# A change to a kernel

A Trainium2 kernel in raw Bass. Each change is traced through the code before it is run; then its result is given, and at the end why.

## The inputs

From the reference program:

~~~python
D_MODEL = 2048
BATCH = 1
SEQ = 512
DEPTH = 2
DEC_BATCH = 8
DEC_SEQ = 1
PAST_LEN = 2048
PAGE_SIZE = 128
N_EVEN = (DEPTH + 1) // 2
N_ODD = DEPTH // 2
BRANCH = D_MODEL // 2
HA = 4
DVA = BRANCH // HA
DKA = DVA // 2
GLA_RANK = 16
GLA_TAU = 16.0
GLA_CHUNK = 64
HB = 4
DVB = BRANCH // HB
DKB = DVB // 2
RET_CHUNK = 128
ROPE_BASE = 10000.0
HC = 8
DC = BRANCH // HC
SB_BLOCK = 128
SB_OFFSET_NEAR = 4.0
SB_OFFSET_FAR = 10.0
DG = 8
DGC = BRANCH // DG
D_CHUNK = 128
RMS_EPS = 1e-6
EVEN_SIZES = (HA * DKA, HA * DKA, HA * DVA, GLA_RANK, HA * DVA, HB * DKB, HB * DKB, HB * DVB, HB * DVB)
ODD_SIZES = (HC * DC, HC * DC, HC * DC, HC * DC, BRANCH, BRANCH, BRANCH)
W_EVEN = HA * DVA + HB * DVB
W_ODD = HC * DC + BRANCH
kernel_name = 'hybrid_gla_retnet_stickbreak_chunkmlp_step'
~~~

The reference program's inputs, by name, type and shape:

~~~text
x_prompt: float32 [1, 512, 2048]
x_sample: float32 [8, 1, 2048]
state_gla: float32 [1, 8, 4, 128, 256]
state_ret: float32 [1, 8, 4, 128, 256]
cache_k: float32 [1, 160, 128, 8, 128]
cache_v: float32 [1, 160, 128, 8, 128]
page_table: int32 [8, 16]
c_prompt: float32 [1, 2048]
c_sample: float32 [8, 2048]
e_norm_g: float32 [1, 2048]
e_w_ada: float32 [1, 2048, 6144]
e_b_ada: float32 [1, 6144]
e_w_in: float32 [1, 2048, 6160]
e_w_a2: float32 [1, 16, 512]
e_b_a: float32 [1, 512]
e_gla_norm_g: float32 [1, 1024]
e_ret_norm_g: float32 [1, 1024]
e_w_out: float32 [1, 2048, 2048]
o_norm_g: float32 [1, 2048]
o_w_ada: float32 [1, 2048, 6144]
o_b_ada: float32 [1, 6144]
o_w_in: float32 [1, 2048, 7168]
o_q_norm_g: float32 [1, 128]
o_k_norm_g: float32 [1, 128]
o_sb_offset: float32 [1, 8]
o_v_norm_g: float32 [1, 1024]
o_w_s: float32 [1, 8, 128, 128]
o_b_s: float32 [1, 8, 128]
o_w_out: float32 [1, 2048, 2048]
~~~

## The kernel

This version passes the check below. Parts that the changes do not touch are left out, as marked.

~~~python
from contextlib import ExitStack
import numpy as np
import concourse.bass as bass
from concourse import mybir
F32 = mybir.dt.float32
F32R = mybir.dt.float32r
I32 = mybir.dt.int32
ALU = mybir.AluOpType
ACT = mybir.ActivationFunctionType
P = 128
D = 2048
KC = D // P
# ... lines 13 to 22 left out
HC = 8
# ... lines 24 to 55 left out
def constants():
# ... lines 57 to 66 left out
        m, last = to_mid[:, n * CH], upto[:, n * CH + CH - 1]
# ... lines 68 to 74 left out
    pick = np.zeros((P, HC))
    for q in range(4):
        for e in range(2):
            pick[32 * q + 2 * q + e, 4 * e + q] = 1.0
    c["pick"] = pick
# ... lines 80 to 89 left out
    m, last = CH // 2, CH
# ... lines 91 to 97 left out
CHIP = ("ident", "cum_mid", "cum_small", "chunk_mask", "below", "from_key", "upto_t", "swap", "pick", "fold9")
def build(nc, a, o, cst):
    ctx = ExitStack()
    with ctx:
# ... lines 102 to 104 left out
        def s(name):
            if name not in sems:
                sems[name] = ctx.enter_context(nc.semaphore(name))
            return sems[name]
# ... lines 109 to 123 left out
        per_head = sb("per_head", [P, 3, HC])
# ... lines 125 to 145 left out
        S = region(2 * 256).rearrange("p (n d) -> p n d", n=2)
# ... lines 147 to 186 left out
        OS = region(64).rearrange("p (h b) -> p h b", h=HC)
        GS = region(64).rearrange("p (h b) -> p h b", h=HC)
# ... lines 189 to 191 left out
        orow = z[:, 0:256]
# ... lines 193 to 200 left out
        m3 = ctx.enter_context(nc.psum_tensor("m3", [P, 512], F32))
        M = [m012[:, 512 * n:512 * n + 512] for n in range(3)] + [m3[:, :]]
# ... lines 203 to 432 left out
        def _(pe):
            def mm(out, lhsT, rhs, start=True, stop=True):
                return pe.matmul(out, lhsT, rhs, start=start, stop=stop, skip_group_check=True)
# ... lines 436 to 443 left out
            def tile_unit(name, i, u, hh, par, stage, mix=None, turn_=None, part=(0, 8), half=None):
                b = unit_ready(name, i, u)
                turn_ = hh if turn_ is None else turn_
                for k in range(*part):
# ... lines 448 to 451 left out
                    for w, x in ((hi, act_hi), (hi, act_lo), (lo, act_hi)):
                        for h in range(2):
                            last = mm(pt[par][:, h, 0:HALF], w, x[:, c, HALF * h:HALF * h + HALF],
# ... lines 455 to 462 left out
            def mod_unit(name, i, u, k0, bank):
                sl, loaded = unit(name, i, u)
                pe.wait_ge(s(f"raw{sl}"), loaded)
                for k in range(2):
                    c = k0 + k
                    q = 32 * (c % 4)
                    last = mm(bank[q:q + 9, :], cond[:, c, :], raw[:, sl, 512 * k:512 * k + 512],
                              start=(c < 4), stop=(c >= 12))
                last.then_inc(s("pe_mod"), 1)
            def mod_fold(g, bank):
                pe.wait_ge(s("mod_row"), g + 1)
                for j in range(4):
                    last = mm(bank[:, 9 * j:9 * j + 9], mrow[:, P * j:P * j + P], cm["fold9"][:, :])
# ... lines 476 to 518 left out
            def feature_sum(src, big, small_, done):
                mm(big, ones[:, :], src[:, 0:T])
                mm(small_, ones[:, :], src[:, T:N]).then_inc(s(done), 1)
# ... lines 522 to 541 left out
            def decay_gates():
# ... lines 543 to 545 left out
                for t in range(3):
                    last = mm(M[t], ra_rows[:, P * t:P * t + P], wa2)
# ... lines 548 to 550 left out
                mm(M[0], ra_rows[:, 3 * P:4 * P], wa2)
                for h in range(HEADS):
                    last = mm(M[1][:, 8 * h:8 * h + 8], wa2[:, P * h:P * h + P], ra_rows[:, T:N])
                last.then_inc(s("la_x"), 1)
                yield
            def first0(i, gla):
# ... lines 557 to 572 left out
                if gla:
                    pe.wait_ge(s("lah"), i + 1)
                    for t in range(NT):
                        mm(M[0][:, P * t:P * t + P], lah[:, t, :], cm["cum_mid"][:, :])
                        last = mm(M[1][:, 6 * t:6 * t + 6], lah[:, t, :], cm["cum_small"][:, :])
                    last.then_inc(s("cum"), 1)
                else:
                    mm(M[0], cm["swap"][:, :], G[2][:, 0:T])
                    mm(M[1], cm["swap"][:, :], G[3][:, 0:T])
                    mm(M[2][:, 0:8], cm["swap"][:, :], G[2][:, T:N])
                    mm(M[2][:, 8:16], cm["swap"][:, :], G[3][:, T:N]).then_inc(s("swapped"), 1)
# ... lines 584 to 589 left out
                for t in range(NT):
                    last = mm(M[2][:, P * t:P * t + P], G[3][:, P * t:P * t + P], G[2][:, P * t:P * t + P])
# ... lines 592 to 595 left out
            def key_values(i, half):
# ... lines 597 to 599 left out
                    pe.wait_ge(s("ktok"), i + 1)
                for n in range(4 * half, 4 * half + 4):
                    r = CH * (n % 2)
                    last = mm(M[n % 2][:, 128 * (n % 4 - n % 2):128 * (n % 4 - n % 2) + 256],
                              ktok[r:r + CH, n // 2, :], vtok[r:r + CH, n // 2, :])
                last.then_inc(s("kv"), 1)
            def rest0(i):
                key_values(i, 1)
                yield
                pe.wait_ge(s("st_step"), i * 8 + 8)
                pe.wait_ge(s("sct"), i + 1)
                for e in range(2):
                    for q in range(4):
                        last = mm(M[2][32 * q:32 * q + 32, 256 * e:256 * e + 256], q32, st[:, 2 * q + e, :])
                last.then_inc(s("os"), 1)
                pe.wait_ge(s("s_step"), i * 8 + 8)
                pe.wait_ge(s("carry"), i * 7 + 7)
                for t in range(NT):
                    mm(M[t // 2][:, 256 * (t % 2):256 * (t % 2) + 256], sct[:, t, :], vtok[:, t, :],
                       start=(t % 2 == 0), stop=False)
                for n in range(1, NCH):
                    r, t = CH * (n % 2), n // 2
                    last = mm(M[t // 2][r:r + CH, 256 * (t % 2):256 * (t % 2) + 256], G[2][:, CH * n:CH * n + CH],
                              carry[:, n, :], start=False)
                last.then_inc(s("o"), 1)
                yield
                yield
                yield
                pe.wait_ge(s("o_n"), i + 1)
                for d in range(2):
                    for t in range(NT):
                        tr(M[d][:, P * t:P * t + P], rows[:, t, P * d:P * d + P])
                    for e in range(2):
                        last = mm(M[2][:, 8 * d + 4 * e:8 * d + 4 * e + 4], rows[:, 4 + e, P * d:P * d + P],
                                  cm["pick"][:, 4 * e:4 * e + 4])
                last.then_inc(s("o_t"), 1)
                yield
                yield
            def l0(i, mix, fine=()):
                walk("l0", i, L0_ORDER, i * 6 + T_L0, 1, group=i * 2 + 8, mix=mix, fine=fine)
                finish(mix)
            l0(0, passed(decay_gates(), first0(0, True)))
            with pe.Fori(1, HEADS) as i:
                l0(i, passed(rest0(i - 1), first0(i, True)))
            l0(HEADS, passed(rest0(HEADS - 1), first0(HEADS, False)))
            with pe.Fori(HEADS + 1, 2 * HEADS - 1) as i:
                l0(i, passed(rest0(i - 1), first0(i, False)))
            rest = rest0(2 * HEADS - 1)
            l0(2 * HEADS - 1, last_passed(rest0(2 * HEADS - 2), first0(2 * HEADS - 1, False), rest), FINE)
            for u, part in ((0, (0, 4)), (0, (4, 8)), (1, (0, 4)), (1, (4, 8)),
                            (2, (0, 6)), (3, (0, 6)), (2, (6, 8)), (3, (6, 8))):
                t, hh = OUT_FIRST[u]
                if hh == 0 and part[0] == 0:
                    pe.wait_ge(s("evac"), T_OUT0 + t - 1)
                tile_unit("out0", 0, u, hh, (T_OUT0 + t) % 2, 1 if t == 0 else None, part=part)
                if u == 0:
                    go_on(rest)
                if u == 1 and part[0] == 0:
                    finish(rest)
            with pe.Fori(1, 8) as j:
                walk("out0", j, OUT_ORDER, j * 2 + T_OUT0, T_OUT0 % 2)
            pe.wait_ge(s("x_sq"), 2)
            feature_sum(tmp[4], M[0], M[1][:, 0:8], "x_ss")
            def l1a_mix():
                for n in range(L1A_STEPS):
                    for r in range(4):
                        if n == Q_SUM[r]:
                            pe.wait_ge(s("q_sq"), r + 1)
                            for t in range(2):
                                mm(M[t], ones[:, :], tmp[t][:, 0:T])
                                last = mm(M[2][:, 8 * t:8 * t + 8], ones[:, :], tmp[t][:, T:N])
                            last.then_inc(s("q_ss"), 1)
                    if n == Q_SUM[3] + 2:
                        pe.wait_ge(s("q_col"), 1)
                        tr(M[1][0:64, 0:P], qcol).then_inc(s("q_t"), 1)
                    yield
            mix = l1a_mix()
            for j in range(4):
                walk("l1a", j, L1A_ORDER, j * 4 + T_L1A, T_L1A % 2, stage=2 if j == 0 else None, mix=mix)
            finish(mix)
            def pick(n):
                pe.wait_ge(s("orow"), n)
                for e in range(2):
                    last = mm(M[3][:, 384 + 4 * e:388 + 4 * e], orow[:, P * e:P * e + P],
                              cm["pick"][:, 4 * e:4 * e + 4])
                last.then_inc(s("picked"), 1)
            def value_pages(i, k):
                if k == 0:
                    pe.wait_ge(s("s_weight"), i + 1)
                for p in (2 * k, 2 * k + 1):
                    slot = value_slot(p)
                    pe.wait_ge(s(f"page{slot}"), value_loads(i, p) * 16)
                    for q in range(4):
                        last = mm(M[3][32 * q:32 * q + NB, 0:256], wv[:, 8 * p:8 * p + 8],
                                  pages[:, slot, 256 * q:256 * q + 256], start=(p == 0), stop=(p == NPAGE - 1))
                    last.then_inc(s("v_free"), 1)
# ... lines 696 to 708 stand in the diff
                    feature_sum(tmp[4], M[0], M[1][:, 0:8], "vd_ss")
                value_pages(i, 0)
                yield
                pe.wait_ge(s("k_sq"), i + 1)
                if first:
                    pe.wait_ge(s("rv"), 1)
                else:
                    pe.wait_ge(s("gated"), i)
                pe.wait_ge(s("ws_in"), i * 32 + 32)
                mm(M[0], ones[:, :], tmp[0][:, 0:T])
                mm(M[1][:, 0:8], ones[:, :], tmp[0][:, T:N])
                tr(M[2][:, 0:P], ws)
                pe.wait_ge(s("vn"), i + 1)
                tr(M[2][0:NB, P:2 * P], tmp[2][:, T:N]).then_inc(s("p0"), 1)
                value_pages(i, 1)
                yield
                pe.wait_ge(s("evac"), i * 5 + (T_L1B + 2))
                pe.wait_ge(s("kn"), i + 1)
                for t in range(NT):
                    tr(M[0][:, P * t:P * t + P], G[0][:, P * t:P * t + P])
                    tr(M[1][:, P * t:P * t + P], G[1][:, P * t:P * t + P])
                    last = tr(M[2][:, P * t:P * t + P], tmp[2][:, P * t:P * t + P])
                last.then_inc(s("p1"), 1)
                value_pages(i, 2)
                yield
                pe.wait_ge(s("tok_a"), i + 1)
                pe.wait_ge(s("tok_v"), i + 1)
                for b in range(NT):
                    mm(m012[:, SB_OFF[b]:SB_OFF[b] + T - P * b], G[0][:, P * b:P * b + P], tmp[1][:, P * b:T])
                tr(M[2][0:NB, 256:256 + P], G[0][:, T:N])
                tr(M[2][0:NB, 384:384 + P], G[1][:, T:N]).then_inc(s("z"), 1)
                value_pages(i, 3)
                yield
                value_pages(i, 4)
                yield
                value_pages(i, 5)
                pe.wait_ge(s("rest"), i + 1)
                for b in range(NT):
                    off = SB_OFF[b]
                    last = mm(m012[:, off:off + T - P * b], cm["from_key"][:, :], za[:, off:off + T - P * b],
                              start=True, stop=(b == 3))
                    for l in range(b + 1, NT):
                        last = mm(m012[:, off + P * (l - b):off + T - P * b], ones[:, :],
                                  za[:, SB_OFF[l]:SB_OFF[l] + T - P * l], start=False, stop=(l == 3))
                last.then_inc(s("between"), 1)
                yield
                value_pages(i, 6)
                yield
                value_pages(i, 7)
                pe.wait_ge(s("weight"), i + 1)
                for b in range(NT):
                    mm(M[0][:, P * b:T], vtok1[:, b, :], za[:, SB_OFF[b]:SB_OFF[b] + T - P * b],
                       start=(b == 0), stop=(b == 3))
                for t in range(NT):
                    mm(M[1][:, P * t:P * t + P], vntok[:, t, :], wst, start=True, stop=False)
                    last = mm(M[1][:, P * t:P * t + P], ones[0:1, :], brow[0:1, 0:P], start=False, stop=True)
                last.then_inc(s("oc"), 1)
                yield
            def l1b(i, odd):
                mix = mix1(i)
                walk("l1b", i, L1B_ORDER, i * 5 + T_L1B, (T_L1B + odd) % 2, mix=mix)
                finish(mix)
            l1b(0, 0)
            with pe.Fori(0, 3) as n:
                l1b(n * 2 + 1, 1)
                l1b(n * 2 + 2, 0)
            l1b(7, 1)
            def last_pick():
                pick(8)
                yield
            def transposed(j, t):
                pe.wait_ge(s("evac"), j * 2 + (T_OUT1 + t + 1))
                if not (isinstance(j, int) and j == 0):
                    pe.wait_ge(s("yo"), j * 2 + (t - 1))
                    pe.wait_ge(s("ys"), j * 2 + (t - 1))
                y = G[2 + t]
                for q in range(NT):
                    tr(M[t][:, P * q:P * q + P], y[:, P * q:P * q + P])
                tr(M[2 + t][0:NB, 0:P], y[:, T:N]).then_inc(s("y1_t"), 1)
            def turn(j, first):
                yield
                if not first:
                    transposed(j - 1, 1)
                yield
                yield
                transposed(j, 0)
                yield
            mix = turn(0, True)
            go_on(mix)
            for u, (t, hh) in enumerate(OUT1_FIRST):
                if u % 2 == 0:
                    pe.wait_ge(s("evac"), T_OUT1 + t - 1)
                tile_unit("out1", 0, u, hh, (1 + t) % 2, 3 if t == 0 else None, last_pick() if u == 0 else None, u % 2)
                go_on(mix)
            walk("out1", 1, OUT_ORDER, T_OUT1 + 2, 1, mix=turn(1, False))
            with pe.Fori(2, 8) as j:
# ... lines 805 to 807 left out
        def _(act):
# ... lines 809 to 1102 left out
            act.wait_ge(s("g1_clamp"), HC)
            sigmoid(pair_c).then_inc(s("g1_sig"), 1)
            act.wait_ge(s("pe_tile"), tile_no("out1", 0, 0))
            for c in TAKE1:
                if c == TAKE1[0]:
                    act.wait_ge(s("gated"), HC - 1)
                if c == KC - 1:
                    act.wait_ge(s("gated"), HC)
# ... lines 1111 to 1113 left out
            act.wait_ge(s("kv_out"), 64 * HC)
# ... lines 1115 to 1137 left out
        def _(dve):
# ... lines 1139 to 1461 left out
            dve.wait_ge(s("act_ready"), 32)
            evac_first(0, 2)
            lo("out0", 0, 4)
            evac_first(1, 3)
            lo("out0", 0, 5)
            add_squares(0, 0, True)
            step.straight()
            with dve.Fori(1, 8) as j:
                step.body(j, 1, 4)
                out0(j)
            step.end(7, 4)
            add_squares(7, 1, last=True)
            for part in range(4):
                norm(1, part)
            dve.wait_ge(s("act_ready"), 48)
            dve.wait_ge(s("x1_out"), 16)
            step(dve.memset(tmp[4], 0.0))
            step.straight()
            def gelu_arg(y, x):
                step(ts_(y, y, 0.044715, 1.0, ALU.mult, ALU.add))
                step(stt(y, y, GELU, x, ALU.mult, ALU.mult))
                return ts_(y, y, -40.0, None, ALU.max)
            def key_page(b, p, to):
                if p == 0:
                    dve.wait_ge(s("qb"), b * 16 + 16)
                slot = key_slot(p)
                dve.wait_ge(s(f"page{slot}"), b * 128 + 16 * (p // 2 + 1))
                for h in range(HC):
                    kpage = pages[:, slot, P * h:P * h + P]
                    last = dve.tensor_tensor_reduce(kpage, kpage, qb[:, P * h:P * h + P], 1.0, 0.0,
                                                    ALU.mult, ALU.add, to[:, 8 * p + h:8 * p + h + 1])
                last.then_inc(s("k_free"), 1)
            def key_pages(b, k, to):
                for p in (2 * k, 2 * k + 1):
                    key_page(b, p, to)
            def pair(r):
                return g23 if r % 2 else g01
            def value_gate(r, k):
                g = pair(r)
                if k == 0:
                    dve.wait_ge(s("vd_x2"), r + 1)
                    gelu_arg(pair_b, g).then_inc(s("vd_u"), 1)
                if k == 1:
                    dve.wait_ge(s("vd_sig"), r + 1)
                    tt(g, g, pair_b, ALU.mult).then_inc(s("vd_g"), 1)
                    dve.wait_ge(s("vd_g"), r + 1)
                    step(copy(wide[:, 2 * r + 8:2 * r + 10, :].rearrange("p c n -> p (c n)"), g))
                if k == 3:
                    dve.wait_ge(s("vd_g2"), r + 1)
                    step(tt(tmp[4], tmp[4], tmp[2], ALU.add))
                    tt(tmp[4], tmp[4], tmp[3], ALU.add).then_inc(s("vd_sq"), 1)
                    dve.wait_ge(s("vd_sq"), r + 1)
            def l1a_mix():
                for n in range(L1A_STEPS):
                    for r in range(4):
                        if n == Q_SUM[r] + 1:
                            dve.wait_ge(s("q_rs"), r + 1)
                            for t in range(2):
                                last = stt(wide[:, 2 * r + t, :], G[r % 2 * 2 + t], cols[:, C_QN:C_QN + 1], tmp[t],
                                           ALU.mult, ALU.mult)
                            step(last)
                        value_gate(r, n - V_AT[r])
                    if n == Q_SUM[3] + 1:
                        copy(qcol.rearrange("p (b h) -> p h b", b=NB), wide[:, 0:HC, T:N]).then_inc(s("q_col"), 1)
                    for p in range(NPAGE):
                        if n == KEYS0_AT[p]:
                            key_page(0, p, zs[0])
                    yield
            mix = l1a_mix()
            for j in range(4):
                walk("l1a", j, L1A_ORDER, lambda k, x: copy(halves(G[L1A_TO[k]]), x), T_L1A % 2, mix=mix)
            finish(mix)
            step.straight()
            def masks(x):
                for off in (0, 512, 896, 1024):
                    last = tt(x[:, off:off + P], x[:, off:off + P], cm["below"][:, :], ALU.mult)
                return last
            def rows_kept(n):
                dve.wait_ge(s("v_free"), n * 16)
                copy(orow, M[3][:, 0:256]).then_inc(s("orow"), 1)
            def rows_picked(n):
                dve.wait_ge(s("picked"), n)
                copy(OS[:, :, bass.ds(n - 1, 1)].rearrange("p (q e) b -> p e (q b)", e=2),
                     M[3][:, 384:384 + HC].rearrange("p (e q) -> p e q", e=2)).then_inc(s("mixed1"), 1)
            def gate(n):
                hd = n - 1
                dve.wait_ge(s("g1_sig"), n)
                tt(G[2], G[2], tmp[3], ALU.mult)
                step(tt(G[3], G[3], tmp[4], ALU.mult))
                step(tt(G[4], G[4], G[3], ALU.mult))
                step(ts_(tmp[2][:, T:N], tmp[2][:, T:N], per_head[:, 1, bass.ds(hd, 1)],
                         per_head[:, 2, bass.ds(hd, 1)], ALU.mult, ALU.add))
                to = wide[:, bass.ds(hd + 8, 1), :].rearrange("p c n -> p (c n)")
                copy(GS[:, bass.ds(hd, 1), :].rearrange("p c n -> p (c n)"), G[2][:, T:N])
                tt(to[:, T:N], G[4][:, T:N], tmp[2][:, T:N], ALU.mult)
                dve.wait_ge(s("oc"), n)
                tt(to[:, 0:T], G[4][:, 0:T], M[1], ALU.mult)
                tt(wide[:, bass.ds(hd, 1), 0:T].rearrange("p c n -> p (c n)"), G[2][:, 0:T], M[0], ALU.mult)\
                    .then_inc(s("gated"), 1)
            def mix1(i, odd, last=False):
                first = isinstance(i, int) and i == 0
                zi, zn = zs[odd], zs[1 - odd]
                def keys(at):
                    if at in KEYS_AT and not last:
                        key_pages(i + 1, KEYS_AT.index(at), zn)
                def v_normed():
                    stt(tmp[2], wide[:, bass.ds(i + 8, 1), :].rearrange("p c n -> p (c n)"),
                        cols[:, bass.ds(i + C_VN, 1)], G[5], ALU.mult, ALU.mult).then_inc(s("vn"), 1)
                zv = zi.rearrange("p (g h) -> p g h", h=HC)
                dve.wait_ge(s("k_free"), i * 16 + 16)
                step(stt(zv, zv, SCALE, per_head[:, 0:1, :].to_broadcast([P, NPAGE, HC]), ALU.mult, ALU.add))
                stt(zsa, zi, -1.0, zi, ALU.mult, ALU.max).then_inc(s("zs_abs"), 1)
                if first:
                    value_gate(3, 1)
# ... lines 1576 to 1583 stand in the diff
                tt(later[:, 0:112], zsa[:, 8:120], zsa[:, 16:128], ALU.add)
                step(copy(later[:, 112:120], zsa[:, 120:128]))
                for d in (2, 4):
                    step(tt(later[:, 0:120 - 8 * d], later[:, 0:120 - 8 * d], later[:, 8 * d:120], ALU.add))
                tt(later[:, 0:56], later[:, 0:56], later[:, 64:120], ALU.add).then_inc(s("s_later"), 1)
                keys(1)
                yield
                dve.wait_ge(s("s_sum"), i + 1)
                tt(zi, zi, M[3][:, 256:384], ALU.subtract).then_inc(s("s_lw"), 1)
                if first:
                    value_gate(3, 3)
                else:
                    gate(i)
# ... lines 1597 to 1602 stand in the diff
                yield
                if first:
                    dve.wait_ge(s("rv"), 1)
                    v_normed()
                else:
                    dve.wait_ge(s("kv_out"), i * 64)
                    dve.wait_ge(s("cv_out"), i * 16)
                dve.wait_ge(s("p0"), i + 1)
                tt(wst, M[2][:, 0:P], cm["upto_t"][:, :], ALU.mult)
                copy(srow[0:NB, 2 * P:3 * P], M[2][0:NB, P:2 * P])
                dve.wait_ge(s("k_rs"), i + 1)
                stt(G[0], G[0], cols[:, C_KN:C_KN + 1], tmp[0], ALU.mult, ALU.mult).then_inc(s("kn"), 1)
                keys(4)
                yield
                dve.wait_ge(s("p1"), i + 1)
                copy(vntok, M[2].rearrange("p (t d) -> p t d", t=NT)).then_inc(s("tok_v"), 1)
                keys(5)
                yield
                dve.wait_ge(s("z"), i + 1)
                step(ts_(z, m012[:, 0:SB_ALL], SCALE, per_head[:, 0, bass.ds(i, 1)], ALU.mult, ALU.add))
                step(masks(z))
# ... lines 1624 to 1633 stand in the diff
                gelu_arg(tmp[0], G[4]).then_inc(s("u_u"), 1)
                yield
                dve.wait_ge(s("between"), i + 1)
                tt(z, z, m012[:, 0:SB_ALL], ALU.subtract).then_inc(s("lw"), 1)
                keys(9)
                dve.wait_ge(s("w_e"), i + 1)
                masks(za).then_inc(s("weight"), 1)
                yield
                dve.wait_ge(s("u_sig"), i + 1)
                tt(G[4], G[4], tmp[0], ALU.mult)
                dve.wait_ge(s("evac"), i * 5 + (T_L1B + 5))
                ts_(tmp[3], G[2], -40.0, None, ALU.max)
                ts_(tmp[4], G[3], -40.0, None, ALU.max).then_inc(s("g1_clamp"), 1)
                keys(10)
                yield
            def l1b(i, odd, last=False):
                mix = mix1(i, odd, last)
                walk("l1b", i, L1B_ORDER, None, mix=mix)
                finish(mix)
            l1b(0, 0)
            step.straight()
            with dve.Fori(0, 3) as n:
                step.body(n, 0, 24)
                l1b(n * 2 + 1, 1)
                l1b(n * 2 + 2, 0)
            step.end(3, 24)
            l1b(7, 1, True)
            rows_kept(8)
            dve.wait_ge(s("pe_tile"), tile_no("out1", 0, 0))
            for n, c in enumerate(TAKE1):
                if n == 4:
                    gate(HC)
                if c == 0:
                    rows_picked(8)
                    dve.wait_ge(s("mixed1"), HC)
                    tt(wide[:, 0:HC, T:N], OS, GS, ALU.mult).then_inc(s("mixed1_all"), 1)
                take(3, c, n)
            step.straight()
            def row(j, t):
                dve.wait_ge(s("y1_t"), j * 2 + (t + 1))
                copy(yrow[:, bass.ds(j * 256 + P * t, P)], M[2 + t][0:NB, 0:P]).then_inc(s("ys"), 1)
            def rows_out(j, first):
                yield
                if not first:
                    row(j - 1, 1)
                yield
                yield
                row(j, 0)
                yield
            def out1(j, first=False, ahead=(0, 1)):
                def evac(k, x):
                    dve.wait_ge(s("evac"), j * 2 + (T_OUT1 + k))
                    if not first:
                        dve.wait_ge(s("y1_t"), j * 2 + (k - 1))
                    return residual(1, x, j, k, G[2 + k])
                mix = rows_out(j, first)
                walk("out1", j, OUT_ORDER, evac, 1, mix=mix, ahead=ahead)
            dve.wait_ge(s("act_ready"), 64)
            out1(0, True)
            step.straight()
            with dve.Fori(1, 7) as j:
                step.body(j, 1, 4)
                out1(j)
            step.end(6, 4)
            out1(7, ahead=())
            row(7, 1)
        def layer1_pages(pool):
            pool.wait_ge(s("ptab"), 16)
            pool.wait_ge(s("st_out"), 128)
            pool.wait_ge(s("s_out"), 128)
            ck = a["cache_k"][0].rearrange("n s h d -> n s (h d)")
            def key_page(b, p):
                first = isinstance(b, int) and b == 0
                page = pool.value_load(ptab[0:1, bass.ds(b * NPAGE + p, 1)], min_val=0, max_val=NPOOL - 1)
                if p >= 2 or not first:
                    pool.wait_ge(s("k_free"), b * 16 + (p - 1))
                    pool.sem_inc(s("pool_waited"), 1)
                pool.dma_start(pages[:, key_slot(p), :], ck[bass.ds(page, 1)].rearrange("n s d -> (n s) d"))\
                    .then_inc(s(f"page{key_slot(p)}"), 16)
            def queries(b):
# ... lines 1714 to 1734 left out
            head_weights(HC - 1)
# ... lines 1736 to 1836 left out
_OUTS = [("y_prompt", (1, T, D)), ("y_sample", (NB, 1, D)),
         ("gla_prompt", (1, 1, HEADS, P, 256)), ("gla_sample", (1, NB, HEADS, P, 256)),
         ("ret_prompt", (1, 1, HEADS, P, 256)), ("ret_sample", (1, NB, HEADS, P, 256)),
         ("k_prompt", (1, 1, T, HC, P)), ("v_prompt", (1, 1, T, HC, P)),
         ("k_sample", (1, NB, 1, HC, P)), ("v_sample", (1, NB, 1, HC, P)), ("chunk_v", (1, NB, 1, BR))]
# ... lines 1842 to 1861 left out
~~~

## The check

Each version is built for the chip and then run in the instruction-level simulator with its race detector on. The run must end, and the outputs must be finite and agree with the reference within bounds. A version can fail by a data race, a semaphore race, a deadlock, NaN or inf, wrong values, a read of memory that it has not written, or a refusal by the build. The simulator fills memory that was never written with NaN and refuses most reads of bytes that still belong to an earlier tile.

## Change 1, to the kernel above

~~~diff
--- before.py
+++ after.py
@@ -696,13 +696,13 @@
             def mix1(i):
                 first = isinstance(i, int) and i == 0
                 yield
-                if not first:
-                    pick(i)
                 yield
                 pe.wait_ge(s("s_rest"), i + 1)
                 mm(M[3][:, 256:384], cm["from_key"][:, :], zsa, start=True, stop=False)
                 pe.wait_ge(s("s_later"), i + 1)
                 mm(M[3][:, 256:376], ones[:, :], later, start=False, stop=True).then_inc(s("s_sum"), 1)
+                if not first:
+                    pick(i)
                 yield
                 if first:
                     pe.wait_ge(s("vd_sq"), 4)
@@ -1576,8 +1576,6 @@
                 else:
                     rows_kept(i)
                 yield
-                if not first:
-                    rows_picked(i)
                 dve.wait_ge(s("zs_l"), i + 1)
                 stt(zsa, zi, 0.0, zsa, ALU.max, ALU.add).then_inc(s("s_rest"), 1)
                 dve.wait_ge(s("s_rest"), i + 1)
@@ -1597,6 +1595,7 @@
                 yield
                 copy(tmp[1], wide[:, bass.ds(i, 1), :].rearrange("p c n -> p (c n)"))
                 if not first:
+                    rows_picked(i)
                     dve.wait_ge(s("gated"), i)
                     v_normed()
                 keys(3)
@@ -1624,10 +1623,10 @@
                 stt(za, z, -1.0, z, ALU.mult, ALU.max).then_inc(s("z_abs"), 1)
                 copy(srow[0:NB, 0:2 * P], M[2][0:NB, 256:512]).then_inc(s("srow"), 1)
                 yield
-                keys(7)
                 dve.wait_ge(s("z_l"), i + 1)
                 step(stt(za, z, 0.0, za, ALU.max, ALU.add))
                 masks(za).then_inc(s("rest"), 1)
+                keys(7)
                 yield
                 keys(8)
                 dve.wait_ge(s("u_x2"), i + 1)
~~~

### Trace

1. Hunks in order.
 - PE `mix1`: `pick(i)` moves from its own early stage to just after the `s_sum` matmul. It touches bank M[3] columns 384:392, `orow`, `cm["pick"]` and semaphores `orow` and `picked`.
 - DVE `mix1`: `rows_picked(i)` leaves the place before `dve.wait_ge(s("zs_l"), i + 1)`. It touches M[3][:, 384:392], `OS`, `picked` and `mixed1`.
 - DVE: `rows_picked(i)` returns after the `tmp[1]` copy, before the `gated` wait.
 - DVE: `keys(7)` moves behind the `rest` increment. It touches `pages`, `qb`, `zn` and `k_free`.

2. Can the moved waits deadlock? Trip i=1: DVE runs `rows_kept(1)`, which raises `orow` to 1, then raises `s_rest` to 2 and `s_later` to 2. PE waits for 2 and 2, issues the two sum matmuls, raises `s_sum` to 2, then `pick(1)` finds `orow` >= 1 and raises `picked` to 1. DVE waits `picked` >= 1 one stage later. Trip i=4 needs `orow` 4 and `picked` 4; i=7 needs 7 and 7. `pick(8)` and `rows_picked(8)` follow. Trip 0 skips both calls. The counts match and no cycle appears.

3. Do the `first_mm` flags break a sum in M[3]? The order is now `from_key` with start=True on 256:384, `ones` with start=False, stop=True, then `pick` with start=True. The Trainium skill's PSUM page says such a start clears has_written bits over the bank, but not data. The 256:384 group is already complete, and `value_pages(i, 0)` opens its own group later with `start=(p == 0)`. The sums keep their values.

4. Do the values in 384:392 survive until the late read? `value_pages` writes only `M[3][32 * q:32 * q + NB, 0:256]`; the next sum writes 256:384; `pick(i+1)` waits for `orow` i+1, raised by DVE after its `rows_picked(i)`. No bytes are overwritten.

5. Is the M[3] bank still handed over between engines? In the old order, `pick(i)` preceded the sums, and `rows_picked(i)` preceded the DVE increment of `s_rest`, for which PE waited. PE had no write of M[3] after `s_sum` until `value_pages(i, 0)`, behind `s_weight`.
 In the new order at i=1, PE executes `...stop=True).then_inc(s("s_sum"), 1)` and at once `pick(1)`. Its only wait is `pe.wait_ge(s("orow"), n)`, met since the earlier `rows_kept(1)`. It writes `M[3][:, 384 + 4 * e:388 + 4 * e]` on all 128 partitions.
 Meanwhile DVE passes `dve.wait_ge(s("s_sum"), i + 1)` and issues `tt(zi, zi, M[3][:, 256:384], ALU.subtract)`, on all partitions of the same bank. `s_sum` is raised before `pick`, and PE waits for nothing that this read raises. Neither direction orders the pair.

6. Do disjoint columns excuse it? M[3] is `m3`, [P, 512] F32, exactly 2 KiB: one bank. The PSUM page states that a TensorE write and a VectorE read of one bank and quadrant at once raise PSUM_COLLISION, also at disjoint columns. All four quadrants are shared. The suspicion stands: a bank conflict, from i=1 to i=7.

7. Is there a second one? `rows_picked(i)` now reads M[3][:, 384:392] after DVE has raised `s_lw` and run `gate(i)`. PE's `value_pages(i, 0)` writes M[3] once `s_weight` is i+1. The increment of `s_weight` stands in omitted lines, so whether it waits for this DVE read cannot be shown; no printed PE wait before that write is raised by the read. This is a further possible conflict, and step 5 does not need it.

8. `orow` is `z[:, 0:256]`, and now lives until after `s_sum`. The printed DVE write `step(ts_(z, m012...` follows `picked` and the `z` wait, so it is safe. Whether `later` aliases that region stands in omitted lines. `gate(i)` writes `GS`, not `OS`, so its place before `rows_picked(i)` is harmless.

9. Does the `keys(7)` move hurt? `rest` now comes earlier; the `srow` copy, the last printed DVE read of `m012` before it, still precedes it in program order. `za` is complete at `masks(za).then_inc(s("rest"), 1)`. `keys(7)` writes pages and `zn`, not `za`, and still precedes `keys(8)`, so the `k_free` order is kept. This hunk closes.

10. Weighing: arithmetic, counts and flags hold. The certain lack of ordering is between `pick(i)` and the DVE read of 256:384 in bank M[3], first at i=1. The race detector should report it as a PSUM bank conflict before any value is compared. The remaining doubt is whether the detector works by bank or only by bytes.

Verdict before the run: it fails with a data race (chance of passing: 13 in 100).

### Result

The version failed with a data race.

~~~text
PsumBankConflict: PSUM bank conflict (core 0): DVE READ(m3) and the earlier PE WRITE(m3) both use PSUM bank 7, partitions 0-31, and nothing orders them: the earlier instruction is PE instruction #9579 and engine DVE is only synchronized with PE instructions through #9577.
Prior Instruction I-9232 :  PE Matmult out=[dt.float32@m3_set+388:[[512, 128], [1, 4]]] in=[dt.float32@c_pick_set+4:[[8, 128], [1, 4]], dt.float32@arena_set+6360:[[16600, 128], [1, 128]]] start_tensor_calc=True stop_tensor_calc=True tile_size=(128, 128) tile_position=(0, 0)  update:S[picked]++1
Current Instruction I-15998 : DVE TensorTensor wait:S[s_sum]>=R[DVE_tmp_15944] out=[dt.float32@mod0_set+248:[[432, 128], [1, 128]]] in=[dt.float32@mod0_set+248:[[432, 128], [1, 128]], dt.float32@m3_set+256:[[512, 128], [1, 128]]] op=AluOpType.subtract  update:S[s_lw]++1
~~~

## Trying a fix

Step 5 found this: PE I-9232 is `pick`'s second matmul at m3+388, DVE I-15998 the `s_lw` subtraction at m3+256. DVE knows PE through #9577, not #9579. `pick` must precede `s_sum`; reading before `s_lw` also closes step 7's gap without another PE wait.

~~~diff
--- before.py
+++ after.py
@@ -698,10 +698,10 @@
                 yield
                 yield
+                if not first:
+                    pick(i)
                 pe.wait_ge(s("s_rest"), i + 1)
                 mm(M[3][:, 256:384], cm["from_key"][:, :], zsa, start=True, stop=False)
                 pe.wait_ge(s("s_later"), i + 1)
                 mm(M[3][:, 256:376], ones[:, :], later, start=False, stop=True).then_inc(s("s_sum"), 1)
-                if not first:
-                    pick(i)
                 yield
                 if first:
@@ -1588,4 +1588,6 @@
                 yield
                 dve.wait_ge(s("s_sum"), i + 1)
+                if not first:
+                    rows_picked(i)
                 tt(zi, zi, M[3][:, 256:384], ALU.subtract).then_inc(s("s_lw"), 1)
                 if first:
@@ -1596,5 +1598,4 @@
                 copy(tmp[1], wide[:, bass.ds(i, 1), :].rearrange("p c n -> p (c n)"))
                 if not first:
-                    rows_picked(i)
                     dve.wait_ge(s("gated"), i)
                     v_normed()
~~~

`s_sum` now covers `pick` and both sums, so both DVE reads follow every PE write. Whatever orders the subtraction before `value_pages(i, 0)` also covers the earlier DVE copy. The sum's start clears bits, not columns 384:392, and counts stay equal. The new risk is `later`: DVE now writes it without first waiting for `picked`, which matters if it shares bytes with `orow`; its placement is left out. A pass is more likely. Chance of passing: 80 in 100.

The patched version passed the check.

The run confirms that no conflict is left in the simulator; no chip ran it. The patch cures the fault but gives up `pick` behind the sums and puts the copy ahead of `s_lw`. "`pick` must precede `s_sum`" is too strict: a PE wait for `s_lw` at i + 1 before `pick(i)` would order the subtraction first, and a separate bank would need neither order. The risk of `later` is new only against the kernel before change 1; the failing version already wrote it without first waiting for `picked`. "Follow every PE write" omits `value_pages(i, 0)`, which comes later. That step 7's gap closes, and `later`'s placement, rest on left-out lines.

## Why change 1 failed

The deciding rule is on the Trainium skill's PSUM page: two engines in one bank and quadrant need an order, disjoint columns included. Before the change, PE ran `pick(i)` ahead of the sum matmuls, so `s_sum` covered its write for the DVE subtraction. By that page an overlap on a chip raises PSUM_COLLISION (status 1004) and mostly gives the reader wrong data; not run.

The trace in hindsight. The forecast was right. Step 5 decided it, by finding no wait between `pick(i)` and the `s_sum` read; step 6 supplied the bank rule. The message settles the doubt of step 10: for these two engines' accesses in PSUM the detector works by bank, not only by bytes, since columns 388:392 and 256:384 are disjoint. Steps 7 and 8 rested partly on left-out lines. Whether step 7's conflict was real in the failing version stays open.

To carry over. When a TensorE write is moved behind the matmul whose semaphore releases a VectorE or ScalarE access, check whether it shares that access's PSUM bank and quadrant, even at disjoint columns. If it does, some wait must order the two, in either direction. If its own reader moves too, find the wait that orders that reader before the bank's next write.
